# A change to a kernel

A Trainium2 kernel in Tile. Each change is traced through the code before it is run; then its result is given, and at the end why.

## The inputs

From the reference program:

~~~python
D_MODEL = 1024
BATCH = 1
SEQ = 2048
DEPTH = 1
GRID_W = 64
CTX_LEN = 256
N_MIXERS = 2
N_A_LAYERS = (DEPTH + N_MIXERS - 1) // N_MIXERS
N_B_LAYERS = DEPTH // N_MIXERS
EPS = 1e-6
HG_EXPAND = 128
HG_HEADS = D_MODEL // HG_EXPAND
HG_DK = HG_EXPAND
HG_DV = D_MODEL // HG_HEADS
HG_F = HG_HEADS * HG_DK
CHUNK = 64
D_RNN = D_MODEL
LRU_BLOCKS = 4
LRU_BW = D_RNN // LRU_BLOCKS
LRU_CONV_W = 4
LRU_C = 8.0
D_FF = 2816
FFN_CONV_W = 3
kernel_name = "hybrid_hgrn2_rglru_convffn_prefix_dit"
_drawn_inputs = setup_inputs
def setup_inputs(seed: int = 0) -> dict:
    key = jax.random.key(seed)
    ks = iter(jax.random.split(key, 32))
    nrm = lambda shape, s: jax.random.normal(next(ks), shape, jnp.float32) * s
    D = D_MODEL
    a0 = jax.random.uniform(next(ks), (N_B_LAYERS, 2, D_RNN), jnp.float32, 0.9, 0.999)
    sig = a0 ** (1.0 / LRU_C)
    lam = jnp.log(sig) - jnp.log1p(-sig)
    return {
        "x": nrm((BATCH, SEQ, D), 1.0),
        "c": nrm((BATCH, D), 1.0),
        "ctx": nrm((BATCH, CTX_LEN, D), 1.0),
        "c_ctx": nrm((D,), 1.0),
        "w_ada": nrm((DEPTH, D, 6 * D), D ** -0.5),
        "b_ada": nrm((DEPTH, 6 * D), 0.02),
        "norm_g": 1.0 + nrm((DEPTH, 2, D), 0.02),
        "hg_w_in": nrm((N_A_LAYERS, D, 5 * D), D ** -0.5),
        "hg_lb_logits": nrm((N_A_LAYERS + 1, 2, HG_F), 0.1),
        "hg_gnorm": 1.0 + nrm((N_A_LAYERS, HG_DV), 0.02),
        "hg_w_out": nrm((N_A_LAYERS, D, D), D ** -0.5),
        "lru_w_in": nrm((N_B_LAYERS, D, 2 * D_RNN), D ** -0.5),
        "lru_conv_w": nrm((N_B_LAYERS, LRU_CONV_W, D_RNN), LRU_CONV_W ** -0.5),
        "lru_conv_b": nrm((N_B_LAYERS, D_RNN), 0.02),
        "lru_wa": nrm((N_B_LAYERS, 2, LRU_BLOCKS, LRU_BW, LRU_BW), LRU_BW ** -0.5),
        "lru_ba": nrm((N_B_LAYERS, 2, D_RNN), 0.02),
        "lru_wx": nrm((N_B_LAYERS, 2, LRU_BLOCKS, LRU_BW, LRU_BW), LRU_BW ** -0.5),
        "lru_bx": nrm((N_B_LAYERS, 2, D_RNN), 0.02),
        "lru_lambda": lam,
        "lru_w_out": nrm((N_B_LAYERS, D_RNN, D), D_RNN ** -0.5),
        "ffn_w_up": nrm((DEPTH, D, 2 * D_FF), D ** -0.5),
        "ffn_conv_w": nrm((DEPTH, FFN_CONV_W, 2 * D_FF), FFN_CONV_W ** -0.5),
        "ffn_conv_b": nrm((DEPTH, 2 * D_FF), 0.02),
        "ffn_w_down": nrm((DEPTH, D_FF, D), D_FF ** -0.5),
        "final_g": 1.0 + nrm((D,), 0.02),
    }
def setup_inputs(seed=0):
    import zlib
    import numpy as np
    out = dict(_drawn_inputs(seed))
    spreads = {}
    factors = {'ctx': 8.0,
     'c_ctx': 6.804,
     'norm_g': 3.368,
     'hg_lb_logits': 8.0,
     'hg_gnorm': 4.748,
     'ffn_conv_b': 5.261,
     'final_g': 2.82}
    for name, (base, spread) in spreads.items():
        noise = np.random.default_rng([zlib.crc32(name.encode()), seed]).standard_normal(out[name].shape)
        drawn = base * np.exp(spread * noise) if base else spread * noise
        out[name] = __import__('jax').numpy.asarray(drawn.astype(out[name].dtype))
    for name, factor in factors.items():
        out[name] = (out[name] * factor).astype(out[name].dtype)
    return out
~~~

## The kernel

This version passes the check below. Parts that the changes do not touch are left out, as marked.

~~~python
import numpy as np
from contextlib import ExitStack
import concourse.bass as bass
import concourse.tile as tile
import concourse.bacc as bacc
from concourse import mybir
from concourse.bass_utils import run_bass_kernel_spmd
F32 = mybir.dt.float32
F32R = mybir.dt.float32r
BF16 = mybir.dt.bfloat16
U32 = mybir.dt.uint32
AF = mybir.ActivationFunctionType
OP = mybir.AluOpType
# ... lines 14 to 16 left out
D = 1024
T = 2048
TC = 256
NH = 8
KT = 8
NT = T // 128
# ... lines 23 to 25 left out
HALF = T // 2
# ... lines 27 to 36 left out
NSC = 3
NS = 12
# ... lines 39 to 48 left out
def body(ctx, tc, a, out):
    nc = tc.nc
    pe, act, dve, pool, sp = nc.tensor, nc.scalar, nc.vector, nc.gpsimd, nc.sync
    cst = ctx.enter_context(tc.tile_pool(name="cst", bufs=1))
    dr = ctx.enter_context(tc.tile_pool(name="dr", bufs=1, space=DRAM))
    m_rows = [dr.tile([1, D], F32, name=f"m_row{i}") for i in range(4)]
    stash = [dr.tile([128, 2, NH, 2, 128], F32, name=f"stash{i}") for i in range(NT)]
# ... lines 56 to 58 left out
    ident = cst.tile([128, 128], F32, name="ident")
# ... lines 60 to 63 left out
        return cst.tile(list(shape), dt, name=name)
# ... lines 65 to 69 left out
    def split(h, l, src):
        act.activation(h, src, AF.Copy)
# ... lines 72 to 78 left out
    decb = small("decb", (128, NH, NT))
    def pool_(stack, name, bufs=1, **kw):
        return stack.enter_context(tc.tile_pool(name=name, bufs=bufs, reuse_waits="tile", **kw))
    def is_late(h, t):
        return h == NH - 1 and t == NT - 1
    def transpose4(xt, g, psp, tag, bufs):
        tp = psp.tile([128, 4, 128], F32, name="tp", tag=tag, bufs=bufs)
        for j in range(4):
            k = g * 4 + j
            pe.transpose(tp[:, j, :], xt[:, k * 128:(k + 1) * 128], ident)
        return tp
    def transpose_mod(xt, hm, g, psp, A, B, tag, bufs, on_act):
        modulate(transpose4(xt, g, psp, tag, bufs), hm, g, A, B, on_act)
    def modulate(tp, hm, g, A, B, on_act):
        for j in range(4):
            k = g * 4 + j
            if on_act:
                act.activation(hm[:, k, :], tp[:, j, :], AF.Identity, bias=B[:, k:k + 1],
                               scale=A[:, k:k + 1])
            else:
                dve.tensor_scalar(hm[:, k, :], tp[:, j, :], A[:, k:k + 1], B[:, k:k + 1],
# ... lines 100 to 103 left out
    Sf = hp.tile([128, NH, 128], F32, name="Sf")
    Sb = hp.tile([128, NH, 128], F32, name="Sb")
    late = Sf[:, 0:4]
# ... lines 107 to 110 left out
    fix = pool_(c1, "fix")
# ... lines 112 to 121 left out
    class Hidden:
        def __init__(self, u, unit, xp, ps, x=None):
            self.u, self.unit, self.xp, self.ps, self.x = u, unit, xp, ps, x
            self.sq = []
            self.nc = 128 * sum(t < 0 for t in GROUPS[unit // 3][unit % 3])
        def load(self):
            if self.x is None:
                self.x = self.xp.tile([128, KT, UN], F32, name="xT", tag="xT")
            sp.dma_start(self.x, a["xt"][self.unit])
        def squares(self, g):
            if not self.sq:
                parts.pop(("l", self.u), None)
                self.sq.append(place(PLACE["l", self.u], [128, KT, UN], F32, "sq"))
            ks = slice(g * 4, g * 4 + 4)
            act.activation(self.sq[0][:, ks], self.x[:, ks], AF.Square)
        def sums(self, i):
# ... lines 138 to 140 left out
        def scales(self):
# ... lines 142 to 144 left out
        def total(self):
            self.zs = z = self.ps.tile([128, NSC, 2], F32, name="zs", tag="tr")
            for s in range(NSC):
                pe.matmul(z[:, s], self.sq[0][:, 0, s * 128:(s + 1) * 128], ones[:, 0:2],
                          start=True, stop=True)
        def root(self):
            rs = self.xp.tile([128, NSC], F32, name="rsx", tag="rsx", bufs=2)
            rms_scale(rs, self.zs[:, :, 0], NSC, D)
            self.rs = rs
        def spread0(self):
            self.dg = self.xp.tile([128, NSC, 128], F32, name="dg", tag="dg")
            diag(self.dg, self.rs)
        def spread(self):
            z = self.ps.tile([128, 1, UN], F32, name="zr", tag="tr")
# ... lines 159 to 163 left out
        def modulate(self, k):
            for m, c in ((1, slice(0, self.nc)), (0, slice(self.nc, UN))):
# ... lines 166 to 169 left out
        def high(self, ks):
            act.activation(part("h", self.u)[:, ks], self.x[:, ks], AF.Copy)
# ... lines 172 to 174 left out
        def pairs(self):
            def pair(k):
                self.modulate(k)
                self.modulate(k + 1)
                self.high(slice(k, k + 2))
                self.low(slice(k, k + 2))
            return [lambda k=k: pair(k) for k in range(0, KT, 2)]
        def steps(self):
            return [lambda: (self.load(), self.squares(0), self.squares(1)),
                    lambda: [self.sums(i) for i in range(3)], self.scales,
                    lambda: (self.spread(), self.scaled(0), self.scaled(1))] + self.pairs()
    def diag(dst, w):
        n = w.shape[-1]
        dve.tensor_tensor(dst, ident.rearrange("p (o n) -> p o n", o=1).to_broadcast([128, n, 128]),
# ... lines 189 to 193 left out
    def head_tiles():
        feat = [tuple(wp.tile([128, KT, 128], F32R, name=n, tag=n) for n in ("wh", "wl"))
                for _ in range(2)]
        return feat, *[wp.tile([128, KT, 384], F32R, name=n, tag=n, bufs=1) for n in ("vh", "vl")]
# ... lines 198 to 207 left out
    def begin(xp, ps):
# ... lines 209 to 211 left out
        silv = sil.rearrange("p (two k) -> p k two", two=2)
        hid = [Hidden(u, u, xp, ps, x) for u, x in
               enumerate((place(5, [128, KT, UN], F32, "xT"), place(4, [128, KT, UN], F32, "xT"),
# ... lines 215 to 225 left out
        def high_w(ty):
            raws[ty] = raws[ty].rearrange("p (k n) -> p k n", k=KT)
            act.activation(type_parts(w, ty)[0], raws[ty], AF.Copy)
# ... lines 229 to 231 left out
        hid[0].load()
# ... lines 233 to 237 left out
        hid[1].load()
# ... lines 239 to 245 left out
        e2 = p0.tile([128, 2, 16], F32, name="e2")
        eb = p0.tile([128, 32], F32, name="eb")
        pool.memset(eb, float(np.e))
        bp = p0.tile([128, 8], F32, name="bp")
        acc = p0.tile([128, 2, 8], F32, name="dot")
# ... lines 251 to 257 stand in the diff
            qs = slice(q * 4, q * 4 + 4)
            diag(dgs[:, qs], sil[:, qs])
        def spread_s(q):
            qs = slice(q * 4, q * 4 + 4)
            pe.matmul(spread[q], ones, dgs[:, qs].rearrange("p s n -> p (s n)"),
                      start=True, stop=True)
        def copy_s(q):
            act.activation(silrow[:, q // 2, q % 2 * 512:(q % 2 + 1) * 512], spread[q], AF.Copy)
# ... lines 266 to 269 left out
            pool.tensor_tensor(e2f, eb, e2f, OP.pow)
            dve.scalar_tensor_tensor(bp, vec[:, V_BA + 8:V_BA + 16], 1.0, ng, OP.add, OP.mult)
        def bounds2():
            dve.tensor_tensor(mx, e2[:, 0], e2[:, 1], OP.add)
            dve.reciprocal(mx, mx)
# ... lines 275 to 281 stand in the diff
                          start=k == 0, stop=k == KT - 1)
            return z[:, :, 0]
        def dot(j, m):
            junk = xp.tile([128, D], F32, name="junk", tag="acc")
            dve.scalar_tensor_tensor(junk, blocks[j, 1], 1.0, silrow[:, m], OP.mult, OP.mult,
# ... lines 287 to 298 left out
        def gates(k):
            if not zs:
                zs.extend(ps.tile([128, UN], F32, name="z", tag="pj", bufs=3) for _ in range(2))
# ... lines 302 to 308 left out
        steps = {"lb": bounds, "lb2": bounds2}
        for q in range(4):
            for n, f in (("diag", diag_s), ("sr", spread_s), ("src", copy_s)):
                steps[f"{n}{q}"] = lambda f=f, q=q: f(q)
        for u, x in enumerate(hid[:2]):
            for i, n in enumerate(("sa", "sb", "sc")):
                steps[f"{n}{u}"] = lambda x=x, i=i: x.sums(i)
            for n, f in (("tot", x.total), ("rs", x.root), ("dg", x.spread0), ("spr", x.spread)):
                steps[f"{n}{u}"] = f
            for i in range(2):
                steps[f"sq{u}{i}"] = lambda x=x, i=i: x.squares(i)
                steps[f"u{u}{i}"] = lambda x=x, i=i: x.scaled(i)
        for j in range(KT):
            for i, n in enumerate("ab"):
                steps[f"dt{j}{n}"] = lambda j=j, i=i: dot(j, i)
            one = slice(j, j + 1)
            for n, f in (("pb", lambda j: ada(j, 0)), ("pa", lambda j: ada(j, 1)), ("B", shift),
                         ("A", scale), ("hm", hid[0].modulate), ("g", gates)):
                steps[f"{n}{j}"] = lambda j=j, f=f: f(j)
            steps[f"hi{j}"] = lambda s=one: hid[0].high(s)
            steps[f"lo{j}"] = lambda s=one: hid[0].low(s)
        for ty in range(5):
            steps[f"wh{ty}"] = lambda ty=ty: high_w(ty)
            steps[f"wl{ty}"] = lambda ty=ty: low_w(ty)
        for q in range(4):
            two = slice(2 * q, 2 * q + 2)
            steps[f"h1m{q}"] = lambda q=q: [hid[1].modulate(2 * q + i) for i in range(2)]
            steps[f"h1h{q}"] = lambda s=two: hid[1].high(s)
            steps[f"h1l{q}"] = lambda s=two: hid[1].low(s)
        for n in ORDER:
            steps[n]()
        return w, zs, hid
# ... lines 341 to 346 left out
    def w_out_part(v, k):
        if (v, k) not in wos:
# ... lines 349 to 355 left out
            wos.update({key: w[:, i] for i, key in enumerate(keys)})
        return wos[v, k]
    rest_of_wo = []
    def mixer_scan():
        xp = pool_(c1, "xp", side="right")
        ps = pool_(c1, "ps", space=PSUM)
        with tc.manual_schedule():
            head0, begun, hid = begin(xp, ps)
        c0.close()
        gp = pool_(c1, "gp", side="right")
# ... lines 366 to 371 left out
        def mask(name):
            m = fix.tile([128, 4, 32], F32, name=name)
# ... lines 374 to 393 left out
        pool.affine_select(out=my[:, 1::2], in_=my[:, 1::2], pattern=[[64, 2], [1, 32]],
                           compare_op=OP.is_ge, fill=0.0, base=32, channel_multiplier=-1)
        mxu = mx.rearrange("p a b -> p (a b)").bitcast(U32)
        myu = by_two(my).bitcast(U32)
        d1 = fix.tile([128, NS, SEG], BF16, name="d1")
# ... lines 399 to 423 stand in the diff
            lat = slice(g0, NS)
            nq = UN - 32 * g0
            vh, vl = part("h", u), part("l", u)
            slot = count["F"] % 2
            count["F"] += 1
            F = Fs[slot]
            n_todo = len(todo)
            def fill(m=1):
                done[0] += m
                while todo and (n_todo - len(todo)) * pace < done[0] * n_todo:
                    todo.pop(0)()
            done = [0]
            for d in range(2):
                if begun:
                    z = begun[d]
                else:
                    z = ps.tile([128, UN], F32, name="z", tag="pj", bufs=3)
                    mm3(z, *feat[d], vh, vl)
                zv = z.rearrange("p (c t) -> p c t", t=32)
                act.activation(F[:, d, :, 1:SEG], zv if d else zv[:, :, 31::-1], AF.Sigmoid)
# ... lines 444 to 449 stand in the diff
            def values(s, n):
                z = ps.tile([128, n], F32, name="z", tag="pj", bufs=3)
# ... lines 452 to 473 stand in the diff
                qz = ps.tile([128, nq], F32, name="z", tag="pj", bufs=3)
                mm3(qz, wvh[:, :, 256:384], wvl[:, :, 256:384], vh, vl)
            act.activation(q, qz, AF.Sigmoid)
            dve.tensor_tensor(q, qz, q, OP.mult)
            if not s0:
                fill(2)
            S = gp.tile([128, 2, NS, SEG], F32, name="S", tag="S")
            for d in range(2):
                dve.tensor_tensor_scan(S[:, d].rearrange("p c t -> p (c t)"),
                                       F[:, d].rearrange("p c t -> p (c t)"),
                                       d1.rearrange("p c t -> p (c t)"), 0.0, OP.mult, OP.max)
            ke = gp.tile([128, 2, NS, 32], F32, name="ke", tag="ke", bufs=2)
# ... lines 486 to 488 left out
            for d in range(2):
                Fr = F[:, d, lat].rearrange("p c t -> p (c t)")[:, ::-1]
                dr_ = d1[:, lat].rearrange("p c t -> p (c t)")[:, ::-1]
                dve.tensor_tensor_scan(Fr, Fr, dr_, 1.0, OP.mult, OP.max)
            rt = gp.tile([128, 2, NS], F32, name="rt", tag="rt", bufs=2)
            dve.reciprocal(rt[:, :, lat], S[:, :, lat, 32])
            qp = gp.tile([128, 3, NS, 32], F32, name="qp", tag="qp", bufs=2)
            qv = q.rearrange("p (c t) -> p c t", t=32)
            dve.tensor_tensor(qp[:, 0, lat], qv, F[:, 0, lat, 32:0:-1], OP.mult)
            dve.tensor_tensor(qp[:, 1, lat], qv, F[:, 1, lat, 1:SEG], OP.mult)
            tot = S[:, :, :, 32].rearrange("p d (s g) -> p d s g", g=4)
            TB, TX = TBs[slot], TXs[slot]
            sd = gp.tile([128, 2, NSC], F32, name="sd", tag="sd", bufs=2)
# ... lines 502 to 505 left out
            pool.tensor_tensor(sd, pre[:, :, :, 3], tot[:, :, :, 3], OP.mult)
# ... lines 507 to 509 left out
            pool.tensor_copy(decb[:, h, tiles[s0]:tiles[-1] + 1], sd[:, 1, s0:])
# ... lines 511 to 514 left out
            def scaled(dst, src, w):
                w = w[..., None].to_broadcast(list(w.shape) + [32])
                dve.tensor_tensor(dst, src, w, OP.mult)
            def seg(x):
                return x.rearrange("p (s g) t -> p s g t", g=4)[:, s0:]
            TBf = TB.rearrange("p r s g -> p r (s g)")
            kd = gp.tile([128, 2, NS, 32], F32, name="kd", tag="kd")
            scaled(kd, ke, TBf[:, 1:3])
            qi = gp.tile([128, 2, NS, 32], F32, name="qi", tag="qi", bufs=2)
            scaled(qi[:, :, lat], qp[:, 0:2, lat], TBf[:, 0:4:3, lat])
            far = seg(qp[:, 2])
            scaled(far[:, :, 0::2], seg(qp[:, 1])[:, :, 0:2], TX[:, s0:, 0::2])
            scaled(far[:, :, 1::2], seg(qp[:, 0])[:, :, 2:4], TX[:, s0:, 1::2])
            def walk(x, *ap):
                return bass.AP(tensor=x.tensor, offset=x.offset, ap=[list(x.ap[0]), *ap])
            def every_other(x, n, odd):
                return walk(x[:, 0, g0 + odd], [(NS + 1 - 2 * odd) * n, 2],
                             [2 * n, (NS - g0) // 2], [1, n])
            kx = gp.tile([128, NS, 32], F32, name="kx", tag="kx", bufs=2)
            act.activation(kx[:, g0:].rearrange("p (a c) t -> p c a t", c=2),
                           every_other(ke, 32, 0), AF.Copy)
            for x, odd in ((ke, 1), (qp, 0)):
# ... lines 537 to 577 stand in the diff
                dve.copy_predicated(by_two(af.rearrange("p (a b) -> p a b", b=32)), myu,
# ... lines 579 to 621 stand in the diff
                c = i * D
                for k in range(KT):
                    raw = rawp.tile([128, D], F32, name="raw", tag="raw")
                    sp.dma_start(raw, a["w_ada"][k * 128:(k + 1) * 128, c:c + D])
                    if k == 0:
# ... lines 627 to 632 left out
                for n in range(2):
                    z = ps.tile([1, 512], F32, name="z", tag="pj", bufs=3)
                    pe.matmul(z, ones[:, 0:1], acc[:, n * 512:(n + 1) * 512], start=True, stop=True)
                    act.activation(row[:, n * 512:(n + 1) * 512], z, AF.Copy)
                sp.dma_start(m_rows[i], row)
                yield
        def gate1():
            g1 = xp.tile([128, D], F32, name="g1", tag="xT")
            gate_row(g1, 0, 2 * D)
            g1s.append(g1)
        def out_weight(k):
# ... lines 644 to 648 left out
            else:
                rest_of_wo.append(raw)
        def last_tile():
            t, ko, rows = NT - 1, {}, gp.tile([128, 2, NS], F32, name="rt", tag="rt", bufs=2)
            parts_ = ((0, slice(0, 4)), (1, slice(4, NH - 1)))
            ois, n = {}, lambda hs: slice(0, hs.stop - hs.start)
            ss, rs = rows[:, 0, 0:NH - 1], rows[:, 1, 0:NH - 1]
            def load():
                for p, hs in parts_:
                    for i, tag in enumerate(("wh", "wl")):
                        ko[i, p] = wp.tile([128, 4, 2, 128], F32, name="ko", tag=tag)
                        sp.dma_start(ko[i, p][:, n(hs)], stash[t][:, i, hs])
            def inter():
                for p, hs in parts_:
                    oi = ois[p] = ps.tile([128, 4, 128], F32, name="oi", tag="pj", bufs=3)
                    for h in range(hs.start, hs.stop):
                        pe.matmul(oi[:, h % 4], ko[0, p][:, h % 4, 1], Sb[:, h], start=True, stop=True)
                    o = ko[1, p][:, n(hs), 0]
                    dve.tensor_tensor(o, o, oi[:, n(hs)], OP.add)
                    act.activation(oi[:, n(hs)], o, AF.Square)
            def norms():
                for p, hs in parts_:
                    dve.tensor_reduce(ss[:, hs], ois[p][:, n(hs)], AX.X, OP.add)
                rms_scale(rs, ss, NH - 1, 128)
            def gated(p, hs):
                for h in range(hs.start, hs.stop):
                    o = ko[1, p][:, h % 4]
                    dve.scalar_tensor_tensor(o[:, 0], o[:, 0], rs[:, h:h + 1], o[:, 1],
                                             OP.mult, OP.mult)
            def states(p, hs):
                for h in range(hs.start, hs.stop):
                    dve.scalar_tensor_tensor(Sb[:, h], Sb[:, h], decb[:, h, t:t + 1],
                                             ko[0, p][:, h % 4, 0], OP.mult, OP.add)
            def turn(p, hs):
                tp = ps.tile([128, 4, 128], F32, name="tp", tag="pj", bufs=3)
                for h in range(hs.start, hs.stop):
                    pe.transpose(tp[:, h % 4], ko[1, p][:, h % 4, 0], ident)
                split(gh0[:, hs], gl0[:, hs], tp[:, n(hs)])
            return ([load, inter, norms] + [lambda a=a, f=f: f(*a) for f in (gated, turn, states)
# ... lines 688 to 694 stand in the diff
                if g == h == 0:
                    w = head0
                else:
# ... lines 698 to 705 stand in the diff
                    if h > 0 and steps < 16 * (g + 1):
# ... lines 707 to 723 stand in the diff
    gh0, gl0 = g_tiles(hp)
    mixer_scan()
    c1.close()
    A2, B2 = small("A2"), small("B2")
    sh2, sc2 = small("sh2"), small("sc2")
# ... lines 729 to 735 left out
    RIGHT = ("B11", "T2", "T1", "T3", "B21", "B22", "T4")
# ... lines 737 to 762 left out
    class Pair:
        def __init__(self, half, c):
            self.half, self.c, self.w = half, c, {}
        def load(self, p):
            self.raw = []
            for b in (self.c, NFF + self.c):
                r = p.tile([128, 2, 4, 128], F32, name="raw", tag="raw", bufs=4)
                sp.dma_start(r.rearrange("p i k n -> p (i k n)"), a["w_up"][b])
                self.raw.append(r)
        def sums(self, p, e):
# ... lines 773 to 791 left out
    begun = []
    first_pairs = [Pair(1, q) for q in range(2)]
    fa, fr, fp = [ctx.enter_context(ExitStack()) for _ in range(3)]
    def mixer_out(c3):
# ... lines 796 to 798 left out
        wk = pool_(c4, "wk", 2)
        wk2 = pool_(c5, "wk2", 2)
        ps = pool_(c3, "ps2", 2, space=PSUM)
        wo7 = wk.tile([128, D], F32R, name="wo7", tag="wo7", bufs=1)
        wos["l", KT - 1] = wo7
# ... lines 804 to 810 stand in the diff
            if t:
                kqs[t - 1] = load_stash(0, t - 1)
            kq, og = kqs.pop(t), gts.pop(t)
            between = list(between)
            ss = wk.tile([128, NH], F32, name="ss8", tag="ss8")
            rs = wk.tile([128, NH], F32, name="rs8", tag="rs8")
            q4s = [slice(q4 * 4, (q4 + 1) * 4) for q4 in range(2)]
            ois = []
            for hs in q4s:
                oi = ps.tile([128, 4, 128], F32, name="oi", tag="oi")
                for j in range(4):
                    h = hs.start + j
                    pe.matmul(oi[:, j], kq[:, h, 1], Sb[:, h], start=True, stop=True)
                ois.append(oi)
            for hs, oi in zip(q4s, ois):
                o = og[:, hs, 0]
                dve.tensor_tensor(o, o, oi, OP.add)
# ... lines 828 to 834 stand in the diff
                dve.tensor_reduce(ss[:, hs], oi, AX.X, OP.add)
            if between:
                between.pop(0)()
            rms_scale(rs, ss, NH, 128)
            for h in range(NH):
# ... lines 840 to 842 left out
        def heads_T(og):
            turns.append(0)
            gh, gl = g_tiles(wk if len(turns) % 2 else hp)
            for q4 in range(2):
                hs = slice(q4 * 4, (q4 + 1) * 4)
                tp = ps.tile([128, 4, 128], F32, name="tp", tag="tr", bufs=4)
                for j in range(4):
                    pe.transpose(tp[:, j], og[:, q4 * 4 + j, 0], ident)
                split(gh[:, hs], gl[:, hs], tp)
            return gh, gl
        def residual(n, lat, gh, gl, between=()):
            cs = slice(n * 512, (n + 1) * 512)
# ... lines 855 to 882 left out
        def turned(xn, between=lambda: None):
            hm = wn.tile([128, KT, 128], F32, name="hm", tag="hm", bufs=3)
            tps = [transpose4(xn, g, ps, "tr", 4) for g in range(2)]
# ... lines 886 to 889 left out
        def norm2(t, hm):
            a, b = hm[:, 0:4], hm[:, 4:8]
            if t % 2:
# ... lines 893 to 896 left out
                odd.append(hm)
                return
            hm1 = odd.pop()
            a1, b1 = hm1[:, 0:4], hm1[:, 4:8]
            dve.tensor_tensor(a1, a1, a, OP.subtract)
            dve.tensor_tensor(b1, b1, a1, OP.subtract)
            put("B11", t, a)
            put("B21", t, b)
            put("T1", t, a1)
            put("T2", t, b1)
            dve.tensor_tensor(b, b, b1, OP.subtract)
            put("T4", t, b)
        turns = []
        h7 = NH - 1
        kqs[NT - 2] = load_stash(0, NT - 2)
        gts[NT - 2] = load_stash(1, NT - 2)
        lat = wn.tile([128, D], F32, name="lat", tag="lat")
        sp.dma_start(lat, a["x"][(NT - 1) * 128:NT * 128])
        with tc.manual_schedule(engines={pe.engine}):
            oi = ps.tile([128, 128], F32, name="oi", tag="oi")
            pe.matmul(oi, late[:, 3], Sb[:, h7], start=True, stop=True)
            o = late[:, 0]
            ss, rs = [wk.tile([128, NH], F32, name=n, tag=n)[:, 0:1] for n in ("ss8", "rs8")]
            dve.tensor_tensor(o, o, oi, OP.add)
            act.activation(oi, o, AF.Square)
            dve.scalar_tensor_tensor(Sb[:, h7], Sb[:, h7], decb[:, h7, NT - 1:NT], late[:, 2],
# ... lines 923 to 925 left out
            dve.scalar_tensor_tensor(o, o, rs, late[:, 1], OP.mult, OP.mult)
            ogs = []
            def turn7():
                tp = ps.tile([128, 128], F32, name="tp", tag="tr", bufs=4)
                pe.transpose(tp, o, ident)
                split(gh0[:, h7], gl0[:, h7], tp)
            dve.tensor_tensor(wo7, rest_of_wo[1], wos["h", h7].bitcast(F32), OP.subtract)
            residual(0, lat, gh0, gl0, (lambda: ogs.append(heads(NT - 2)), lambda: None, turn7))
            residual(1, lat, gh0, gl0)
            gs = [heads_T(ogs.pop())]
        gts[NT - 3] = load_stash(1, NT - 3)
        sp.dma_start(conv[:, 0:V_CN], a["conv"])
        ogs.append(heads(NT - 3))
        gts[NT - 4] = load_stash(1, NT - 4)
        sp.dma_start(lat_d[NT - 1], lat)
        prev = lat
        for t in range(NT - 2, -1, -1):
            lat = wn.tile([128, D], F32, name="lat", tag="lat")
            sp.dma_start(lat, a["x"][t * 128:(t + 1) * 128])
            if t:
                xn = wn.tile([128, D], F32, name="xn", tag="xn", bufs=1)
                steps = norm_steps(prev, xn)
            if t > 1:
                ogs.append(heads(t - 2, steps))
            elif t:
                for f in steps:
# ... lines 952 to 954 left out
            if ogs:
                gs.append(heads_T(ogs.pop(0)))
            if t == 1:
# ... lines 958 to 963 left out
                for q, p in enumerate(first_pairs):
# ... lines 965 to 980 left out
            elif t:
                nxt = []
                def begin_last():
                    nxt.append(wn.tile([128, D], F32, name="xn", tag="xn", bufs=1))
# ... lines 985 to 988 left out
                for q, p in enumerate(first_pairs):
# ... lines 990 to 1004 left out
        with tc.manual_schedule(engines={pe.engine}):
# ... lines 1006 to 1012 left out
            for q in range(2):
# ... lines 1014 to 1016 left out
                act.activation(u2, z, AF.Copy)
                al.append((z, u2))
# ... lines 1019 to 1035 left out
    ps = pool_(fp, "psa", 2, space=PSUM)
# ... lines 1037 to 1042 left out
    class Middle:
# ... lines 1044 to 1070 left out
        def out(self):
# ... lines 1072 to 1076 left out
            vt = v[:, 0:HALF].rearrange("p (j i n) -> p i j n", i=2, n=128)
# ... lines 1078 to 1090 left out
    todo = []
    for half in (1, 0):
        for s in range(NFF // 2):
            pairs = [Pair(half, 2 * s + q) for q in range(2)]
            order = RIGHT
            if half == 1 and s == 0:
                pairs = first_pairs
                order = ("T1", "B22", "T3", "T4")
# ... lines 1099 to 1131 left out
    bank = {}
# ... lines 1133 to 1135 left out
    def prepare(g):
        if g >= len(todo):
            return
        half, s, n, q, pairs = todo[g]
# ... lines 1140 to 1150 left out
    def up_step(g):
        half, s, n, q, pairs = todo[g]
# ... lines 1153 to 1214 left out
    ps = pool_(fb, "psb", 8, space=PSUM)
# ... lines 1216 to 1221 left out
    sums = mk.tile([128, 2, NT], F32, name="sums")
# ... lines 1223 to 1225 left out
    st = {}
# ... lines 1227 to 1439 left out
~~~

## The check

Each version is built for the chip and then run in the instruction-level simulator with its race detector on. The run must end, and the outputs must be finite and agree with the reference within bounds. A version can fail by a data race, a semaphore race, a deadlock, NaN or inf, wrong values, a read of memory that it has not written, or a refusal by the build. The simulator fills memory that was never written with NaN and refuses most reads of bytes that still belong to an earlier tile. Tile gives a tile its slot at its first write; tiles of one tag take their slots in the order in which the code first writes them, while other ready work may be reordered; a deadlock over slots is found when the kernel is built. The race detector takes semaphore waits and drains, with what follows from them, as order. Queue order serves between TensorE's matmuls and transposes, except in the row-tile case below; on another engine it does not order a compute instruction's write after an earlier compute instruction's read, whatever the distance. It also counts as data races, when nothing orders them, two engines on one PSUM bank and 32-partition quadrant, reads included; two matmuls from different row tiles of one tiling mode into one bank and quadrant; and two Pool instructions in which different Q7 cores both read or both write the same 16 partitions, the cores being counted from each operand's start partition. A wait on an engine's compute instruction covers its earlier compute instructions. Most reads of SBUF or PSUM bytes last written under another tensor's name are refused, padding included.

## Change 1, to the kernel above

~~~diff
--- before.py
+++ after.py
@@ -251,7 +251,7 @@
         dgs = place(2, [128, 16, 128], F32, "dgs")
         silrow = xp.tile([128, 2, D], F32, name="silrow", tag="xT")
         spread = [ps.tile([128, 512], F32, name="z", tag=t, bufs=n)
-                  for t, n in (("pj", 3), ("pj", 3), ("pj", 3), ("o", 1))]
+                  for t, n in (("pj", 3), ("pj", 3), ("pj", 3), ("kv", 1))]
         ng = vec[:, V_NG:V_NG + 8]
         e2f = e2.rearrange("p a b -> p (a b)")
         def diag_s(q):
@@ -275,7 +275,7 @@
             dve.tensor_tensor(lb, e2[:, 0], mx, OP.mult)
             dve.tensor_tensor(oml, e2[:, 1], mx, OP.mult)
         def by_pe(j, i):
-            z = ps.tile([128, 2, 64], F32, name="z", tag="sc", bufs=2)
+            z = ps.tile([128, 2, 64], F32, name="z", tag="sc", bufs=3)
             b = blocks.pop((j, i)).rearrange("p (k n) -> p k n", k=KT)
             for k in range(KT):
                 pe.matmul(z, b[:, k], silv[:, k, :, None].to_broadcast([128, 2, 64]),
@@ -399,25 +399,22 @@
         pool.memset(d1, 0.0)
         pool.memset(d1[:, :, 0:1], 1.0)
         Fs = [fix.tile([128, 2, NS, SEG], F32, name=f"F{i}") for i in range(2)]
-        ABs = [[fix.tile([128, 128], F32, name=f"AB{i}{d}") for d in range(2)] for i in range(2)]
+        ABs = [[fix.tile([128, 128], F32, name=f"AB{i}{d}") for d in range(2)] for i in range(NSC)]
         TBs = [fix.tile([128, 4, NSC, 4], F32, name=f"TB{i}") for i in range(2)]
         TXs = [fix.tile([128, NSC, 4], F32, name=f"TX{i}") for i in range(2)]
         for i in range(2):
             pool.memset(Fs[i], 1.0)
             pool.memset(TBs[i], 1.0)
-            for d in range(2):
-                pool.memset(ABs[i][d], 0.0)
-        count = {"F": 0, "A": 0}
-        def with_h(todo, hid):
-            a0, a1, b0, a2, b1, b2 = todo
-            load, sums, scales, spread, *pairs = hid.steps()
-            return [load, a0, a1, sums, b0, scales, a2, b1, b2, spread] + pairs
+        for pair in ABs:
+            for m in pair:
+                pool.memset(m, 0.0)
+        count = {"F": 0}
         def mm3(o, sh, sl, mh, ml):
             for k in range(KT):
                 pe.matmul(o, sh[:, k], mh[:, k], start=k == 0, stop=False)
                 pe.matmul(o, sh[:, k], ml[:, k], start=False, stop=False)
                 pe.matmul(o, sl[:, k], mh[:, k], start=False, stop=k == KT - 1)
-        def unit(h, w, u, tiles, todo, begun=None, pace=6):
+        def unit(h, w, u, tiles, section, todo, begun=None, pace=6, keep=True):
             feat, wvh, wvl = w
             s0 = sum(t < 0 for t in tiles)
             g0 = 4 * s0
@@ -444,6 +441,9 @@
                 j = d * NH + h
                 dve.tensor_scalar(F[:, d, :, 1:SEG], F[:, d, :, 1:SEG],
                                   oml[:, j:j + 1], lb[:, j:j + 1], OP.mult, OP.add)
+                if d:
+                    for f in section:
+                        f()
                 fill(1 + d)
             v = gp.tile([128, NSC, 128], F32, name="v", tag="v", bufs=2)
             sts, qts = {}, {}
@@ -452,22 +452,31 @@
                 c = slice(s * 128, (s + 1) * 128)
                 mm3(z, vh[:, :, c], vl[:, :, c], wvh[:, :, 0:n], wvl[:, :, 0:n])
                 if n > 256:
-                    qt = gp.tile([128, 128], F32, name="qt", tag="at", bufs=2)
+                    qt = gp.tile([128, 128], F32, name="qt", tag="qt", bufs=1)
                     act.activation(qt, z[:, 256:], AF.Copy)
                     qts[s] = qt
                 act.activation(v[:, s], z[:, 0:128], AF.Copy)
                 st = late
                 if not is_late(h, tiles[s]):
-                    st = gp.tile([128, 3, 128], F32, name="st", tag="st", bufs=4)
+                    st = gp.tile([128, 3, 128], F32, name="st", tag="st", bufs=6)
                 act.activation(st[:, 1], z[:, 128:256], AF.Sigmoid)
                 dve.tensor_tensor(st[:, 1], z[:, 128:256], st[:, 1], OP.mult)
                 sts[s] = st
+            def ctx_values():
+                z = ps.tile([128, s0, 128], F32, name="z", tag="pj", bufs=3)
+                mm3(z, wvh[:, :, 0:128], wvl[:, :, 0:128], vh[:, :, 0:s0 * 128],
+                    vl[:, :, 0:s0 * 128])
+                vt = gp.tile([128, s0, 128], F32, name="vt", tag="kt", bufs=3)
+                act.activation(vt, z, AF.Copy)
+                return vt
             q = gp.tile([128, nq], F32, name="q", tag="q", bufs=2)
             if s0:
                 qz = ps.tile([128, nq], F32, name="qz", tag="tr")
                 for s in range(s0, NSC):
                     values(s, 384)
                     fill(1)
+                vt = ctx_values()
+                for s in range(s0, NSC):
                     pe.transpose(qz[:, (s - s0) * 128:(s - s0 + 1) * 128], qts[s], ident)
                 fill(1)
             else:
@@ -537,41 +546,44 @@
                 w = every_other(rt[..., None], 1, odd).to_broadcast([128, 2, (NS - g0) // 2, 32])
                 x = every_other(x, 32, odd)
                 dve.tensor_tensor(x, x, w, OP.mult)
-            if s0:
-                z = ps.tile([128, s0, 128], F32, name="z", tag="pj", bufs=3)
-                mm3(z, wvh[:, :, 0:128], wvl[:, :, 0:128], vh[:, :, 0:s0 * 128],
-                    vl[:, :, 0:s0 * 128])
-                vt = gp.tile([128, s0, 128], F32, name="vt", tag="kt", bufs=3)
-                act.activation(vt, z, AF.Copy)
-                z = ps.tile([128, s0, 128], F32, name="z", tag="pj", bufs=3)
-                for s in range(s0):
-                    pe.transpose(z[:, s], vt[:, s], ident)
-                act.activation(v[:, 0:s0], z, AF.Copy)
-            else:
+            if not s0:
                 for s in range(NSC):
                     values(s, 256)
                     fill(1)
             fill(len(todo))
-            kvb, kts, ats = [], {}, {}
-            def part_a(s):
+            kts, ats, before = [], {}, {}
+            def ways(s):
+                return [d for d in range(2) if tiles[s] != (NT - 1, 0)[d]]
+            def part_t():
+                if s0:
+                    z = ps.tile([128, s0, 128], F32, name="z", tag="pj", bufs=3)
+                    for s in range(s0):
+                        pe.transpose(z[:, s], vt[:, s], ident)
+                    act.activation(v[:, 0:s0], z, AF.Copy)
+                two = ps.tile([128, 2, 2, 128], F32, name="tr", tag="tr")
+                one = ps.tile([128, 2, 128], F32, name="tr", tag="kv")
+                for s, tr in enumerate((two[:, 0], two[:, 1], one)):
+                    for d in ways(s):
+                        pe.transpose(tr[:, d], kd[:, d, 4 * s:4 * s + 4], ident)
+                    kt = gp.tile([128, 2, 128], F32, name="kt", tag="kt", bufs=3)
+                    ds = slice(ways(s)[0], ways(s)[-1] + 1)
+                    act.activation(kt[:, ds], tr[:, ds], AF.Copy)
+                    kts.append(kt)
+                for s in range(s0, NSC):
+                    qb = qi[:, 1, 4 * s:4 * s + 4].rearrange("p g t -> p (g t)")
+                    if is_late(h, tiles[s]):
+                        pool.tensor_copy(late[:, 3], qb)
+                    else:
+                        sp.dma_start(stash[tiles[s]][:, 0, h, 1], qb)
+            def part_s(s, sc):
                 g4 = slice(4 * s, 4 * s + 4)
-                tr = ps.tile([128, 2, 128], F32, name="tr", tag="tr")
-                for d in range(2):
-                    pe.transpose(tr[:, d], kd[:, d, g4], ident)
-                kt = gp.tile([128, 2, 128], F32, name="kt", tag="kt", bufs=3)
-                act.activation(kt, tr, AF.Copy)
-                kts[s] = kt
-                if s < s0:
-                    return
-                sc = ps.tile([128, 3, 128], F32, name="sc", tag="sc", bufs=2)
                 zig = [[64, 2], [(NS + 1) * 32, 2], [1, 32]]
                 pe.matmul(sc[:, 0], kx[:, g4], walk(qp[:, 0, 4 * s], *zig), start=True, stop=True)
                 for d in (1, 0):
                     qx = walk(qp[:, d, 4 * s + 1 - d], [(2 - d) * NS * 32, 2], [64, 2], [1, 32])
                     pe.matmul(sc[:, 2 - d], ke[:, d, g4], qx, start=True, stop=True)
-                at = gp.tile([128, 128], F32, name="at", tag="at", bufs=2)
-                af, ab = ABs[count["A"] % 2]
-                count["A"] += 1
+                at = gp.tile([128, 128], F32, name="at", tag="at", bufs=3)
+                af, ab = ABs[s]
                 act.activation(af[64:128, 0:64], sc[64:128, 1, 64:128], AF.Copy)
                 act.activation(af[0:64, 64:128], sc[0:64, 2, 64:128], AF.Copy)
                 dve.copy_predicated(ab, mxu, sc[:, 0])
@@ -579,43 +591,59 @@
                                     sc[:, 1:3, 0:64].rearrange("p c (a b) -> p c a b", b=32))
                 dve.tensor_tensor(at, af, ab, OP.add)
                 ats[s] = at
-            def part_b(s):
-                g4 = slice(4 * s, 4 * s + 4)
-                kt = kts[s]
-                kv = ps.tile([128, 2, 128], F32, name="kv", tag="kv")
-                for d in range(2):
-                    pe.matmul(kv[:, d], kt[:, d], v[:, s], start=True, stop=True)
-                if s < s0:
-                    kb = gp.tile([128, 3, 128], F32, name="kb", tag="st", bufs=4)
-                    act.activation(kb[:, 0], kv[:, 1], AF.Copy)
-                    kvb.append(kb[:, 0])
-                    if s == 0:
-                        dve.tensor_copy(Sf[:, h], kv[:, 0])
+            def part_k():
+                two = ps.tile([128, 2, 2, 128], F32, name="kv", tag="tr")
+                one = ps.tile([128, 2, 128], F32, name="kv", tag="kv")
+                kvs = two[:, 0], two[:, 1], one
+                for s, kv in enumerate(kvs):
+                    for d in ways(s):
+                        pe.matmul(kv[:, d], kts[s][:, d], v[:, s], start=True, stop=True)
+                if s0:
+                    kb = gp.tile([128, s0, 128], F32, name="kb", tag="st", bufs=6)
+                    for s in range(s0):
+                        act.activation(kb[:, s], kvs[s][:, 1], AF.Copy)
+                    dve.scalar_tensor_tensor(Sb[:, h], kb[:, 1], sd[:, 1, 0:1], kb[:, 0],
+                                             OP.mult, OP.add)
+                for s, (t, kv) in enumerate(zip(tiles, kvs)):
+                    if s >= s0 and t:
+                        act.activation(sts[s][:, 2], kv[:, 1], AF.Copy)
+                        if not is_late(h, t):
+                            q_ = act if h == NH - 1 and t > NT - 4 else sp
+                            q_.dma_start(stash[t][:, 0, h, 0], sts[s][:, 2])
+                    before[s] = forward.get(h)
+                    if t == NT - 1:
+                        continue
+                    S_ = Sf[:, h]
+                    if s < NSC - 1 or keep:
+                        S_ = gp.tile([128, 128], F32, name="Sx", tag="Sx", bufs=4)
+                    if before[s] is None:
+                        dve.tensor_copy(S_, kv[:, 0])
                     else:
-                        dve.scalar_tensor_tensor(Sf[:, h], Sf[:, h], sd[:, 0, s:s + 1], kv[:, 0],
+                        dve.scalar_tensor_tensor(S_, before[s], sd[:, 0, s:s + 1], kv[:, 0],
                                                  OP.mult, OP.add)
-                        dve.scalar_tensor_tensor(Sb[:, h], kvb[1], sd[:, 1, 0:1], kvb[0],
-                                                 OP.mult, OP.add)
-                    return
-                st = sts[s]
-                o = ps.tile([128, 128], F32, name="o", tag="o")
-                pe.matmul(o, qi[:, 0, g4], Sf[:, h], start=True, stop=False)
+                    forward[h] = S_
+            def part_o(s, o):
+                pe.matmul(o, qi[:, 0, 4 * s:4 * s + 4], before[s], start=True, stop=False)
                 pe.matmul(o, ats[s], v[:, s], start=False, stop=True)
+                t, st = tiles[s], sts[s]
                 act.activation(st[:, 0], o, AF.Copy)
-                act.activation(st[:, 2], kv[:, 1], AF.Copy)
-                dve.scalar_tensor_tensor(Sf[:, h], Sf[:, h], sd[:, 0, s:s + 1], kv[:, 0],
-                                         OP.mult, OP.add)
-                t = tiles[s]
-                if is_late(h, t):
-                    pool.tensor_copy(st[:, 3], qi[:, 1, g4].rearrange("p g t -> p (g t)"))
-                    return
-                last = h == NH - 1 and t > NT - 4
-                q_ = act if last else sp
-                q_.dma_start(stash[t][:, 1, h], st[:, 0:2])
-                q_.dma_start(stash[t][:, 0, h, 0], st[:, 2])
-                sp.dma_start(stash[t][:, 0, h, 1], qi[:, 1, g4].rearrange("p g t -> p (g t)"))
-            order = ((part_a, 0), (part_a, 1), (part_b, 0), (part_a, 2), (part_b, 1), (part_b, 2))
-            return [lambda f=f, s=s: f(s) for f, s in order]
+                if not is_late(h, t):
+                    q_ = act if h == NH - 1 and t > NT - 4 else sp
+                    q_.dma_start(stash[t][:, 1, h], st[:, 0:2])
+            lats = range(s0, NSC)
+            return part_t, [(s, part_s) for s in lats], part_k, [(s, part_o) for s in lats]
+        def section(outs, turn=None, scores=(), values=None):
+            banks = {}
+            def bank(s):
+                if s not in banks:
+                    banks[s] = ps.tile([128, 4, 128], F32, name="sc", tag="sc", bufs=3)
+                return banks[s]
+            steps = [lambda s=s, f=f: f(s, bank(s)[:, 3]) for s, f in outs]
+            if turn:
+                steps.append(turn)
+                steps += [lambda s=s, f=f: f(s, bank(s)) for s, f in scores]
+                steps.append(values)
+            return steps
         def ada_rest():
             for i in range(4):
                 acc = xp.tile([128, D], F32, name="acc", tag="acc")
@@ -688,7 +716,7 @@
                                             for a in parts_])
         g1s = []
         rest = ada_rest()
-        todo = []
+        todo, outs, last_outs, waiting, forward = [], (), (), (), {}
         steps = 0
         for g, units in enumerate(GROUPS):
             for h in range(NH):
@@ -698,8 +726,11 @@
                     w = load_head(h)
                 for u, tiles in enumerate(units):
                     pace = 8 if (g, h) == (0, NH - 1) and u or (g, h, u) == (1, 0, 0) else 6
-                    todo = list(unit(h, w, u, tiles, todo, begun, pace))
-                    begun = None
+                    parts_now = unit(h, w, u, tiles, section(outs, *waiting), todo, begun, pace,
+                                     u < len(units) - 1)
+                    todo, begun = [], None
+                    outs = last_outs
+                    *waiting, last_outs = parts_now
                     if g == 1 and h == NH - 1 and u == 1:
                         more = last_tile()
                         todo += more[:3]
@@ -707,17 +738,18 @@
                         next(rest, None)
                         steps += 1
                     if g == h == u == 0:
-                        todo = with_h(todo, hid[2])
+                        todo += hid[2].steps()
                     if g == 0 and h == NH - 1:
-                        todo = with_h(todo, Hidden(u, 3 + u, xp, ps))
+                        todo += Hidden(u, 3 + u, xp, ps).steps()
                     if g == 1 and h == NH - 1:
                         if u == 0:
                             todo.append(gate1)
                         for j, k in enumerate(range(3 * u, min(3 * u + 3, KT))):
                             todo.insert(len(todo) if u < 2 else j,
                                         lambda k=k: out_weight(k))
-        k = len(todo) - 6
-        for f in more[3:5] + todo[:k + 2] + more[5:7] + todo[k + 2:] + more[7:]:
+        now = section(outs, *waiting)
+        for f in (more[3:5] + todo + now[:4] + more[5:7] + now[4:] + section(last_outs)
+                  + more[7:]):
             f()
         split(w_out_part("h", KT - 2), w_out_part("l", KT - 2), rest_of_wo[0])
         act.activation(w_out_part("h", KT - 1), rest_of_wo[1], AF.Copy)
@@ -804,7 +836,8 @@
         def load_stash(i, t):
             ko = wk2.tile([128, NH, 2, 128], F32, name=("kq", "og")[i], tag=("kq", "og")[i])
             for hs in ((slice(0, NH),) if t < NT - 3 else (slice(0, NH - 1), slice(NH - 1, NH))):
-                sp.dma_start(ko[:, hs], stash[t][:, i, hs])
+                r = 0 if t or i else 1
+                sp.dma_start(ko[:, hs, r:], stash[t][:, i, hs, r:])
             return ko
         kqs, gts = {}, {}
         def heads(t, between=()):
@@ -828,7 +861,7 @@
                 if between:
                     between.pop(0)()
                 act.activation(oi, o, AF.Square)
-            for h in range(NH):
+            for h in range(NH if t else 0):
                 dve.scalar_tensor_tensor(Sb[:, h], Sb[:, h], decb[:, h, t:t + 1],
                                          kq[:, h, 0], OP.mult, OP.add)
             for hs, oi in zip(q4s, ois):
~~~

### Trace

**Step 1. The diff in order.**
- `spread`: the fourth tile moves from tag `"o"` to `"kv"`. `by_pe`: tag `sc` goes from bufs 2 to 3.
- `ABs`: `NSC` = 3 pairs, indexed by `s`; the memsets cover all of them. `count["A"]` and `with_h` go.
- `unit` gains `section` and `keep`; the section runs after the `d = 1` gate.
- `qt` gets its own tag, bufs 1. `st` goes to 6 bufs. `ctx_values` moves the context value matmul early, with `vt` in tag `kt`.
- `part_a`/`part_b` become `part_t`, `part_s`, `part_k`, `part_o`. Forward states go to `Sx` tiles (bufs 4), or to `Sf[:, h]`. `kb` takes a `st` slot.
- `section`: tag `sc` tiles [128,4,128], bufs 3; quarter 3 holds `o`.
- The main loop pipelines parts over two units; the tail is reordered; `load_stash` skips row 0 of `i = 0`, `t = 0`; `heads` skips the Sb update at `t = 0`.

**Step 2. PSUM banks.** Tags in `ps` (bufs default 1): `pj` 3, `tr` 1, `sc` 3, `kv` 1 make 8. Before: `pj` 3, `tr` 1, `sc` 2, `kv` 1, `o` 1 made 8. Tag `o` has no printed user left. The tile [128,4,128] is 512 fp32 = 2 KiB, one bank; `two` [128,2,2,128] is 2 KiB. `qz` for nq = 256 fits. Eight banks of eight.

**Step 3. The pipeline order.** Let unit n produce (T, S, K, O). After unit 0: `outs = ()`, `*waiting, last_outs = parts_now` gives `waiting = [T0, S0, K0]`, `last_outs = O0`. The arguments for unit 1 are `section(outs=(), T0, S0, K0)`. Then `outs = last_outs = O0`, `waiting = T1,S1,K1`, `last_outs = O1`. Unit 2: `section(O0, T1, S1, K1)`. So O0 runs one section after K0, and `before` is set by K0. For unit 0 `waiting = ()` and `section((),)` returns an empty list. At the end, with last unit L, `outs = O(L-1)`, `waiting = TL,SL,KL`, `last_outs = OL`. `now = section(O(L-1), TL, SL, KL)`, then `section(last_outs)`. Every part runs once.

**Step 4. Lifetimes across units: how long does O(n) hold its inputs?** O(n) runs in unit n+2's section, after unit n+2's F gates but before its `v`, `qi`, `S` and `q` allocations, which follow the section. `v` bufs 2: v(n), v(n+1) live, v(n+2) allocated after the section. `qi` bufs 2: same. `at` bufs 3: `part_o(n)` for all s comes before `part_s(n+1)` in a section, so three suffice. `ke`, `qp`, `kx` bufs 2 are read in S(n), in unit n+1's section. `kd` has one buffer (no bufs): T(n) runs in unit n+1's section before kd(n+1). `sd` bufs 2: K(n) in section n+1, before sd(n+1).

`ABs[s]` rewritten by S(n+1) after `at(n)` was formed: Tile orders it. The quadrants that stay zero are the same ones per pair as before, since each pair is memset in full.

`F`, `TB`, `TX` are not read by the parts printed.

**Step 5. `st`, bufs 6.** Each st is read until O(n) in section n+2; st(n+2) comes after. In flight: st(n+1) 3 plus st(n) 3, then st(n+2) takes n's slots after O(n). For a context unit: `s0` = 2 from `kb[:, 1]` and `sd[:, 1, 0:1]`, so one st, plus kb in K(n). Order of st-tag first writes: values(n), values(n+1) late in unit n+1, and kb(n) in K(n) inside section n+1, before values(n+1). Sequence with units 0,1,2 of group 0: st0 (1), kb0, st1 (3), st2 (3). At st2's first write, live: st1 three; O0 done, so st0 is free and kb0 free. Next head: st(1), taken after O1. Fits. `late` at the last tile uses one fewer slot.

**Step 6. `kt`, bufs 3.** In the context unit, vt takes one `kt` slot during unit n, at `ctx_values`. Earlier, section n did T(n-1) with three kt's, and K(n-1) read them in the same section. So at vt those are dead. T(n) in section n+1: z transposes vt, then kt0, kt1, kt2 are allocated: vt, kt0, kt1 fill three, kt2 needs vt's slot; vt was read by the transposes at the start of `part_t`. Fits. The vt write size is s0*128 = 256, the same as kt. `sc` tile names and `qt`: `qt` bufs 1, values(s) for the range s0..NSC. With s0 = 2 there is one qt; it is transposed after ctx_values. How many tiles in a context unit? nq = UN - 32*g0 = 384 - 256 = 128, one latent. `GROUPS` is left out, but `kb[:, 1]` and `sd` at index 0 imply exactly two context tiles; TC = 256 agrees. One `qt` needed, one slot.

**Step 7. PSUM `tr` tag order.** In unit n+2, the section precedes `qz` for a context unit. T: `two` (tr), `one` (kv); S: none; K: `two` (tr), `one` (kv). T's `two` is evacuated by ACT copies. Then `qz` takes tr after K's reads. Todo steps `total`, `spread` also use tr, each read soon after; they are popped by `fill`, outside the section. Does a filler span qz's life? `qz` is created with `ps.tile` before `values`/`fill`, but its slot comes at first write, the transposes, after the fills up to that point; then `fill(1)` stands between the transposes and `act.activation(q, qz, AF.Sigmoid)`. In that fill a step could take `tr`: `hid.steps` `sums`/`scales` are hidden, `spread` uses "zr" tr. That tile's first write would wait for qz's readers, traced after it. The context units are (0, h, 0). The `Hidden` steps are added to `todo` after unit (0,0,0) and after the (0,7,u) units, so they run in (0,0,1), (0,7,1), (0,7,2) and (1,0,0). With 18 tiles in six units of three, the context tiles sit only in group 0's first unit, so no filler meets `qz`.

**Step 8. Is `o`, sharing a bank with the scores, damaged by `start=True`?** A start clears the bank's bits, so a score matmul between `part_o`'s two matmuls would turn the second into an overwrite. In the section all of `outs` is traced first, each ending in `act.activation(st[:, 0], o, AF.Copy)`. The score matmuls write the same tile, hence the same bank, as that ACT read, and Tile serializes same-bank pairs of two engines within a tensor. So scores wait for the copy, which waits for the second matmul. With outs (2) and scores (0,1,2), the banks are three; with outs (0,1,2) and scores (2), also three. In `part_k`, ACT reads `kv[:, 1]` and DVE reads `kv[:, 0]` of one bank, ordered by the same tracker. The Trainium skill's PSUM page demands order by bank and quadrant even between reads; it holds.

**Step 9. `Sx`, bufs 4.** K(n) writes three; within a head, `before[0]` of n+1 is the last of n. At K(n+1), O(n) has been traced, so only that forward tile and three new ones live: four. Within a head, K(n+2)'s first tile can take the slot of n's last, read by O(n+1) just before in section n+3. No reader comes after a needed reuse.

**Step 10. `Sf` and `late`.** `keep` is false for u = 2, so group 0 ends with `Sf[:, h]` at s = 2; group 1 reads it as `before[0]`. In group 1, tile 15 hits `continue`, so Sf is not rewritten. `late` aliases heads 0 to 3 and is written by values of (1,7,2), long after head 3's readers. Head 7's Sf lies outside. `late[:, 3]` is written in T, `late[:, 2]` in K (t = 15 is truthy), `late[:, 0]` in O; all before mixer_out reads.

**Step 11. Skipped directions.** `ways` gives [1] for tile 15 and [0] for tile 0; the copy takes `ds` accordingly. `kv[:, 0]` of tile 15 and `kv[:, 1]` of tile 0 are never read. Thus `stash[0][:, 0, h, 0]` is never written; `load_stash` uses r = 1 there, and `range(NH if t else 0)` skips its only printed reader. The attention read uses `kq[:, h, 1]`, written in T. Tile 0's last Sb update has no later reader among the printed lines.

**Step 12. The tail and `last_tile`.** `load` reads `stash[15]` for heads 0 to 6. Head 6's O runs in section (1,7,1), before `more[:3]` is popped in (1,7,2). That todo is load, inter, norms and three weights: n = 6, pace 6. `fill(1)` pops load; `fill(2)` pops inter and norms together, so the two `oi` tiles in `pj` never straddle a gate matmul. In the tail `now` has 3 + 1 + 3 + 1 = 8 steps, so `now[:4]` ends with T. Indices 3 to 8 of `more` are gated twice, turn twice, states twice; all run, in that order.

**Step 13. Space.** Growth: AB 1 KiB, `st` 3 KiB, `Sx` 2 KiB, `at` and `qt` 1 KiB, 7 KiB in all. The pool totals stand in unseen lines, so the sum cannot be formed.

**Step 14. `begin`.** `spread[3]` in `kv` is copied out by `copy_s(3)`; unit 0's `kv` comes later. A third `sc` slot only loosens `by_pe`.

**Step 15. Forecast.** No race, slot cycle or unwritten read was found. The riskiest new access is `o` in `bank(s)[:, 3]` beside the scores; the ACT copy of `o`, traced before any score into that bank, closes it. What remains is the 7 KiB of SBUF and ordering in unseen lines. A pass is expected.

Verdict before the run: it passes the check (chance of passing: 80 in 100).

### Result

The version passed the check.

## Why change 1 passed

A near version produced NaN or inf:

~~~text
NonfiniteError: stash0_64 has 131072 nan elements, 50%
~~~

From that version to this one:

~~~diff
--- before.py
+++ after.py
@@ -837,5 +837,6 @@
             ko = wk2.tile([128, NH, 2, 128], F32, name=("kq", "og")[i], tag=("kq", "og")[i])
             for hs in ((slice(0, NH),) if t < NT - 3 else (slice(0, NH - 1), slice(NH - 1, NH))):
-                sp.dma_start(ko[:, hs], stash[t][:, i, hs])
+                r = 0 if t or i else 1
+                sp.dma_start(ko[:, hs, r:], stash[t][:, i, hs, r:])
             return ko
         kqs, gts = {}, {}
@@ -861,5 +862,5 @@
                     between.pop(0)()
                 act.activation(oi, o, AF.Square)
-            for h in range(NH):
+            for h in range(NH if t else 0):
                 dve.scalar_tensor_tensor(Sb[:, h], Sb[:, h], decb[:, h, t:t + 1],
                                          kq[:, h, 0], OP.mult, OP.add)
~~~

For a latent tile, `part_k` copies and stores the backward `kv` product only under `if s >= s0 and t:`, and `ways` drops direction 1 for tile 0. So `stash[0][:, 0, h, 0]` has no writer in this version. The kernel before the change wrote it, with `q_.dma_start(stash[t][:, 0, h, 0], st[:, 2])` for every latent tile except the late one.

The near version still loaded `stash[t][:, i, hs]` whole. For `t = 0`, `i = 0` that is 128 × 8 × 2 × 128 = 262144 elements; the unwritten row is 128 × 8 × 128 = 131072, exactly the "50%" of `stash0_64`. The deciding rule comes from the check: memory never written holds NaN, and the run must be finite.

This version loads only `r:` with `r = 0 if t or i else 1`. Row 1, `kq[:, h, 1]`, is written in `part_t` by `sp.dma_start(stash[tiles[s]][:, 0, h, 1], qb)`. The other row's printed reader, the `Sb` update, is gone through `range(NH if t else 0)`. Both edits are needed: narrowing the load alone would leave `kq[:, h, 0]` without a write for `t = 0` (not run).

No printed line reads `Sb` after that update, so the garbage would likely not reach a chip's result (not run).

The trace in hindsight. Step 11 met the risk that the near run shows: it found the row unwritten and named both lines that avoid it. The last step instead ranked `o` in `bank(s)[:, 3]` as riskiest; its closure in step 8 stands, but the near run concerns step 11.

Step 9 has a false phrase: "K(n) writes three". With `keep` false the third state goes to `Sf[:, h]`, so a head's last unit writes two `Sx` tiles, and in group 1 the tile that hits `continue` writes none. Four slots still suffice. Step 2 is wrong on `qz`: with two context tiles `nq` is 384 - 256 = 128, as step 6 has it, not 256; either width fits one bank.

Steps 6, 7 and 10 inferred the tile placement that the left-out `GROUPS` sets. The pass settles, for the build and simulator, that the 7 KiB of step 13 fits and that the slot orders do not deadlock.

To carry over. When a change stops producing a boundary tile's unused value, check that every bulk load spanning its place and every consumer of that part are narrowed too, even where the result is never used.
